# A change to a kernel

A Trainium2 kernel in Tile. Each change is traced through the code before it is run; then its result is given, and at the end why.

## The inputs

From the reference program:

~~~python
D_MODEL = 1024
BATCH = 1
SEQ = 256
DEPTH = 2
EPS = 1e-6
GLA_HEADS = 4
GLA_DK = 128
GLA_DV = 256
GLA_GATE_RANK = 16
GLA_GATE_TAU = 16.0
GLA_CHUNK = 64
GLA_PROJ = GLA_HEADS * (2 * GLA_DK + 2 * GLA_DV) + GLA_GATE_RANK
SWA_HEADS = 16
SWA_KV_HEADS = 4
SWA_GROUP = SWA_HEADS // SWA_KV_HEADS
SWA_HEAD_DIM = 64
SWA_WINDOW = 128
SWA_BLOCK = 128
ROT_DIM = SWA_HEAD_DIM // 4
ROPE_THETA = 500000.0
PEER_HEADS = 8
PEER_N_KEYS = 128
PEER_EXPERTS = PEER_N_KEYS * PEER_N_KEYS
PEER_TOPK = 16
PEER_QDIM = 256
PEER_BLOCK = 128
CHUNK = 64
Q_BLOCK = 128
D_FF = 4 * D_MODEL
A_HEADS = 4
A_DQK = 128
A_DV = D_MODEL // A_HEADS
B_HEADS = 8
B_NOPE = 128
B_ROPE = 64
B_VDIM = D_MODEL // B_HEADS
B_QLORA = 384
B_KVLORA = 256
ROPE_THETA_2 = 10000.0
N_A = DEPTH // 2
N_B = DEPTH - N_A
A_PROJ = A_HEADS * (2 * A_DQK + A_DV) + D_MODEL + 2 * A_HEADS
_drawn_inputs = setup_inputs
def setup_inputs(seed=0):
    out = dict(first_inputs(seed))
    for name, value in second_inputs(seed + 1).items():
        if name != "x":
            out[name + "_2"] = value
    return out
def setup_inputs(seed=0):
    import zlib
    import numpy as np
    out = dict(_drawn_inputs(seed))
    spreads = {}
    factors = {'norm_g': 3.314,
     'gla_b_g2': 4.359,
     'gla_norm_g': 7.062,
     'kv_mod_b': 6.407,
     'kv_norm_g': 8.0,
     'swa_sinks': 8.0,
     'mod_b_2': 2.682,
     'norm_g_2': 3.094,
     'a_head_norm_2': 8.0,
     'b_q_norm_2': 8.0,
     'kv_mod_b_2': 8.0,
     'kv_norm_2': 8.0,
     'kv_lora_norm_2': 8.0}
    for name, (base, spread) in spreads.items():
        noise = np.random.default_rng([zlib.crc32(name.encode()), seed]).standard_normal(out[name].shape)
        drawn = base * np.exp(spread * noise) if base else spread * noise
        out[name] = __import__('jax').numpy.asarray(drawn.astype(out[name].dtype))
    for name, factor in factors.items():
        out[name] = (out[name] * factor).astype(out[name].dtype)
    return out
~~~

## The kernel

This version passes the check below. Parts that the changes do not touch are left out, as marked.

~~~python
from collections import deque
from contextlib import ExitStack
import numpy as np
import concourse.bass as bass
import concourse.tile as tile
from concourse import act_sets, mybir
from concourse._compat import with_exitstack
F32 = mybir.dt.float32
F32R = mybir.dt.float32r
I32 = mybir.dt.int32
U32 = mybir.dt.uint32
AF = mybir.ActivationFunctionType
ALU = mybir.AluOpType
X = mybir.AxisListType.X
PSUM = bass.MemoryType.PSUM
TABLES = {n: i for i, n in enumerate(act_sets.set_names())}
T = 256
D = 1024
KD = D // 128
# ... lines 20 to 41 left out
):
    _cst(_n, _k)
def _constants():
    p = np.arange(128)
    f = np.arange(128)
    out = {}
    out["ident"] = np.eye(128)
    out["iota"] = np.tile(f, (128, 1))
    def rot(head, half):
        r = np.zeros((128, 128))
        for h in range(0, 128, head):
            for d in range(half):
                r[h + d, h + d + half] = -1.0
                r[h + d + half, h + d] = 1.0
        return r.T
    out["rot1"] = rot(64, 8)
    out["rot2"] = rot(64, 32)
    out["cmask"] = (p[:, None] <= f[None, :]) & (p[:, None] // 64 == f[None, :] // 64)
    swa = np.full((128, 384), NEG)
    swa[:, :128][p[:, None] >= f[None, :]] = 0.0
    m = np.arange(256)
    rel = p[:, None] + 128 - m[None, :]
    swa[:, 128:][(rel >= 0) & (rel < 128)] = 0.0
    out["swa"] = swa
    mla = np.full((128, 384), NEG)
    mla[:, :128][p[:, None] // 64 >= f[None, :] // 64] = 0.0
    mla[:, 128:][(128 + p[:, None]) // 64 >= m[None, :] // 64] = 0.0
    out["mla"] = mla
    sel = np.zeros((128, 4, 128))
    for h in range(4):
        sel[32 * h, h, :] = 1.0
    out["sel"] = sel.reshape(128, 512)
    return np.concatenate([out[n] for n in CONST if n != "_n"], 1).astype(np.float32)
def _inv_freqs():
    f = np.float32
    i1 = f(500000.0) ** (-np.arange(0, 16, 2, dtype=f) / f(16))
    i2 = f(10000.0) ** (-np.arange(0, 64, 2, dtype=f) / f(64))
    c1 = np.zeros(128, f)
    c2 = np.zeros(128, f)
    for h in range(0, 128, 64):
        c1[h:h + 8] = i1
        c1[h + 8:h + 16] = i1
        c2[h:h + 32] = i2
        c2[h + 32:h + 64] = i2
    return c1, c2
def _om(w):
    k, n = w.shape
    w = w.reshape(k // 128, 128, n // 128, 128)
    return [w[:, :, j].transpose(1, 0, 2).reshape(128, k) for j in range(n // 128)]
def _kom(w):
    k, n = w.shape
    b = w.reshape(k // 128, 128, n // 128, 128).transpose(1, 0, 2, 3).reshape(128, -1)
    return [b[:, i:i + 1024] for i in range(0, b.shape[1], 1024)]
def _km(w):
    return [w[k:k + 128] for k in range(0, w.shape[0], 128)]
def _pad(w, n):
    return np.concatenate([w, np.zeros((w.shape[0], n - w.shape[1]), w.dtype)], 1)
def _weight_chunks(a):
    c = []
    def zipped(*lists):
        return [x for group in zip(*lists) for x in group]
    w = a["gla_w_in"][0]
    c += zipped(_km(w[:, 2048:3072]), _km(w[:, 1024:2048]))
    c += _om(_pad(w[:, 3072:3088], 128))
    c += zipped(_om(w[:, 512:1024]), _om(w[:, :512]))
    c += _km(a["gla_w_out"][0])
    def peer(l):
        q = a["peer_w_q"][l]
        r = _kom(q[:, :384]) + _kom(q[:, 384:896]) + _om(q[:, 896:])
        u = a["peer_u"][l].reshape(128, 128, 8, 128)
        v = a["peer_v"][l].reshape(128, 128, 1024)
        r += [u[:, j].transpose(2, 1, 0).reshape(128, 1024) for j in range(128)]
        r += [v[:, j] for j in range(128)]
        return r
    c += peer(0)
    kv = a["kv_w"]
    c += _kom(kv)
    heads = []
    for j in range(8):
        lo = 8 * (j // 4) + j % 4
# ... lines 122 to 128 stand in the diff
        w1 = a["ffn_w1_2"][l]
        r = _kom(w1[:, :128 * GROUP])
        w1 = _om(w1)
        w2 = _km(a["ffn_w2_2"][l])
        r += w1[GROUP:LEAD]
        for j in range(32):
            r += w1[j + LEAD:j + LEAD + 1] + [w2[j]]
        return r
    w = a["a_w_in_2"][0]
    kq = [x for h in range(0, 512, 128) for x in (w[:, 512 + h:640 + h], w[:, h:h + 128])]
    c += _kom(np.concatenate([np.repeat(w[:, 3072:3080], 32, axis=1)] + kq[:2], 1))
    c += _km(w[:, 1024:2048])
    c += [x for m in kq[2:] for x in _om(m)]
    og = w[:, 2048:3072].reshape(4, 2, 128, 2, 512).transpose(3, 0, 2, 1, 4)
    c += [og[e, i].reshape(128, 1024) for e in range(2) for i in range(4)]
    c += _km(a["a_w_out_2"][0])
    c += ffn(0)
    wd = a["w_dkv_2"]
    c += _kom(np.concatenate([wd, wd[:, 256:320]], 1))
    c += _kom(a["b_w_qa_2"][0])
    wu = a["w_ukv_2"].reshape(256, 8, 256)
    kn = _om(wu[:, :, :128].reshape(256, 1024))
    c += [np.concatenate(kn[4 * i:4 * i + 4], 1) for i in range(2)]
    c += _km(wu[:, :, 128:].reshape(256, 1024))
    wb = a["b_w_qb_2"][0].reshape(384, 8, 192)
    for j in range(4):
        rope = np.concatenate([wb[:, 2 * j, 128:], wb[:, 2 * j + 1, 128:]], 1)
        c.append(np.concatenate(_om(rope) + _om(wb[:, 2 * j, :128]), 1))
        c += _om(wb[:, 2 * j + 1, :128])
    c += _km(a["b_w_o_2"][0])
    c += ffn(1)
    return c
def _widths():
    full = 1024
    w = [full] * (1 + 4 + 4 + 8 + 8 + 8)
    w += [full] * (16 + 128 + 128)
    w += [full] * (2 + 2 + 8 + 8)
    w += [full] * (16 + 128 + 128)
    w += [full] * (2 + 4 + 4 + 8 + 8 + 8 + 64)
    w += [full] * (3 + 3 + 2 + 2)
    w += [768, 384] * 4
    w += [full] * (8 + 64)
    return w
WIDTHS = _widths()
MOD_ORDER = []
def _mods(base, parts):
    for q in parts:
        MOD_ORDER.extend(range(base + 8 * q, base + 8 * q + 8))
for _k in range(8):
    MOD_ORDER.extend((8 + _k, _k))
_mods(0, (2, 4, 3, 5))
_mods(96, (1, 0))
_mods(48, (1, 0, 2, 4, 3, 5))
_mods(112, (1, 0, 2, 4, 3, 5))
_mods(208, (1, 0))
_mods(160, (1, 0, 2, 4, 3, 5))
def _mod_tiles(a):
    def rows(w):
        return w.T.reshape(-1, 128, D)
    every = [rows(a["mod_w"][0]), rows(a["mod_w"][1]), rows(a["kv_mod_w"]),
             rows(a["mod_w_2"][0]), rows(a["mod_w_2"][1]), rows(a["kv_mod_w_2"])]
    out = np.empty((224, 128, D), np.float32)
    starts = (0, 48, 96, 112, 160, 208)
    where = {n: i for i, n in enumerate(MOD_ORDER)}
    for s, r in zip(starts, every):
        for i in range(r.shape[0]):
            out[where[s + i]] = r[i]
    return out
def _columns(a):
    def col(v):
        return np.asarray(v).reshape(-1, 128).T
    i1, i2 = _inv_freqs()
    g = a["a_b_gates_2"][0]
    parts = {
        "modb": np.concatenate([col(a["mod_b"]), col(a["kv_mod_b"]), col(a["mod_b_2"]),
                                col(a["kv_mod_b_2"])], 1),
        "norm_g": col(a["norm_g"]), "kv_norm_g": col(a["kv_norm_g"]),
        "final_g": col(a["final_norm_g"]), "norm_g2": col(a["norm_g_2"]),
        "kv_norm2": col(a["kv_norm_2"]), "b_g2": col(a["gla_b_g2"]),
        "b_q_norm": col(a["b_q_norm_2"]), "kv_lora": col(a["kv_lora_norm_2"]),
# ... lines 209 to 214 left out
class Stream:
    RAW, HI, LO = 3, 3, 3
    def __init__(self, k, dram):
        self.k, self.nc, self.dram = k, k.nc, dram
        self.off = [0]
        for w in WIDTHS:
            self.off.append(self.off[-1] + 128 * w)
# ... lines 222 to 250 left out
    def next(self, budget=1400, prepare=True):
        i = self.at
        if prepare:
            self.prepare()
            self.k.pump(budget)
        self.at += 1
        return self.hi.pop(i), self.lo.pop(i)
class Region:
    def __init__(self, ap):
        self.ap, self.at, self.tags = ap, 0, {}
    def tile(self, shape, dtype, name=None, tag=None, bufs=1):
        n = int(np.prod(shape[1:]))
        key = tag or name
        if key not in self.tags:
            self.tags[key] = ([self.cut(n) for _ in range(bufs)], [0])
        tiles, at = self.tags[key]
        at[0] += 1
        t = tiles[at[0] % bufs]
        return t if dtype == F32 else t.bitcast(dtype)
# ... lines 270 to 273 left out
class Stats:
    def __init__(self, k, pool, dim, n, dst=None, tag=""):
        self.k, self.pool, self.dim, self.n, self.dst, self.tag = k, pool, dim, n, dst, tag
        self.seen, self.squares, self.ready, self.first = 0, deque(), deque(), True
        self.ss = k.pw([128, T])
    def add(self, src, scale=1.0):
        q = self.pool.tile([128, T], F32, name="sq", tag="sq" + self.tag, bufs=6)
        self.k.nc.scalar.activation(q, src, AF.Square, scale=scale)
        self.squares.append((self.seen, q))
        self.seen += 1
    def pairs(self, lag=0):
        while self.squares and self.squares[0][0] + lag < self.seen:
# ... lines 286 to 294 left out
            self.ready.append((i, q))
# ... lines 296 to 314 left out
class Fold:
    def __init__(self, k, pool, a, b, squares=None, name="xa", second=None, prep=()):
        self.k, self.a, self.second, self.prep = k, a, second, prep
# ... lines 318 to 321 left out
        if second is not None:
            self.stats.append(Stats(k, squares, D, KD, tag="2"))
# ... lines 324 to 329 left out
    def tile(self, d):
        nc, k = self.k.nc, self.k
        hi, lo = (t[:, d, :T] for t in self.x)
        a = self.a[:, d:d + 1]
        nc.scalar.activation(hi, k.x[:, d], AF.Copy, scale=a)
        for i, st in enumerate(self.stats):
            st.add(k.x[:, d], self.second[:, d:d + 1] if i else 1.0)
        self.end()
        self.late = lambda: nc.vector.scalar_tensor_tensor(lo, k.x[:, d], a, hi.bitcast(F32), op0=ALU.mult,
                                                           op1=ALU.subtract)
        if d % 2:
            for st in self.stats:
                st.pairs(2)
        k.prepare(self.prep, d)
# ... lines 344 to 358 left out
class Kernel:
    def __init__(self, ctx, tc, ins, out, dump=None, stop=None):
# ... lines 361 to 364 left out
        self.live = []
        self.later = ExitStack()
        self.dump_to, self.stop = dump or {}, stop
    def pump(self, budget):
        self.credit = min(self.credit + budget, 2 * budget)
        while self.credit > 0 and self.bg:
            cost = next(self.bg[0], None)
# ... lines 372 to 377 left out
        if self.mod_gen is not None:
            self.mod_due += self.mod_rate
            while self.mod_due >= 1 and self.mod_gen is not None:
                self.mod_due -= 1
                if next(self.mod_gen, None) is None:
# ... lines 383 to 385 left out
    def finish_mods(self):
        for _ in self.mod_gen or ():
            pass
        self.mod_gen = None
    def finish(self, gen):
        while gen in self.bg:
            for _ in self.bg[0]:
# ... lines 393 to 405 left out
    def pw(self, shape):
        return self.psum.tile(shape, F32, name="w", tag="w", bufs=4)
    def pacc(self):
        return [self.psum.tile([128, 512], F32, name="acc", tag="acc", bufs=4) for _ in range(4)]
# ... lines 410 to 418 left out
    def linear(self, out, x, chunk, n=KD, at=0):
        wh, wl = chunk
        for k in range(n):
            s = slice((at + k) * 128, (at + k + 1) * 128)
            self.mm3(out, (wh[:, s], wl[:, s]), (x[0][:, k], x[1][:, k]), k == 0, k == n - 1)
    def linears(self, outs, x, each=lambda: None):
        n = len(outs)
        for c in range(n):
            wh, wl = self.w.next()
            for k in range(8 * c // n, (8 * c + 7) // n + 1):
                js = [j for j in range(n) if 8 * c <= k * n + j < 8 * c + 8]
                for ws, xs in ((wh, x[0]), (wl, x[0]), (wh, x[1])):
                    for j in js:
                        i = k * n + j - 8 * c
                        self.nc.tensor.matmul(outs[j], ws[:, i * 128:(i + 1) * 128], xs[:, k],
                                              start=k == 0 and ws is wh and xs is x[0],
                                              stop=k == KD - 1 and xs is x[1], skip_group_check=True)
            each()
    def first_linears(self, outs, f):
        r = []
        left = [len(outs)]
        def each():
            left[0] -= 1
            if left[0] == 1:
                self.w.prepare()
                r.append(f.close())
        self.linears(outs, f.x, each)
        return r[0]
    def accumulate(self, acc, chunk, x, first, last, each=lambda d: None):
# ... lines 448 to 454 left out
    def tokens(self, acc, x, chunk, k, first, last):
        wh, wl = chunk
        for b in range(2):
            t = slice(b * 128, (b + 1) * 128)
            for (xs, ws, f, l) in ((0, 0, first, False), (0, 1, False, False), (1, 0, False, last)):
                for h in range(2):
                    s = slice(h * 512, (h + 1) * 512)
                    self.nc.tensor.matmul(acc[2 * b + h], x[xs][:, k, t], (wh, wl)[ws][:, s],
                                          start=f, stop=l, skip_group_check=True)
    def mods(self, lo, hi, pool, bufs, ahead=2, each=False, c=None):
# ... lines 465 to 477 left out
        for i in range(lo, hi):
# ... lines 479 to 481 left out
            self.nc.vector.scalar_tensor_tensor(t, t, 1.0, self.cact, op0=ALU.mult, op1=ALU.mult,
                                                accum_out=self.modc[:, n:n + 1])
            if each:
                self.nc.vector.tensor_add(self.modc[:, n:n + 1], self.modc[:, n:n + 1], self.col("modb", n))
            elif n % 8 == 7:
                self.nc.vector.tensor_add(self.modc[:, n - 7:n + 1], self.modc[:, n - 7:n + 1],
# ... lines 488 to 508 left out
    def gain(self, pool, sc, g, name):
        a = pool.tile([128, 8], F32, name=name, tag=name)
        self.nc.vector.scalar_tensor_tensor(a, self.modc[:, sc:sc + 8], 1.0, g, op0=ALU.add,
                                            op1=ALU.mult)
        return a
    def pair(self, pool, n, name, bufs=1):
# ... lines 515 to 523 left out
    def normed(self, pool, srcs, r, a, b, name, after=lambda d: None, prep=((0, 3, 3),)):
        nc = self.nc
        h = self.pair(pool, len(srcs), name) if isinstance(name, str) else name
        late = None
        for d, s in enumerate(srcs):
            late = self.normed_tile(pool, s, r, a[:, d:d + 1], None if b is None else b[:, d:d + 1], h, d, late)
            after(d)
            self.prepare(prep, d)
        late()
        return h
# ... lines 534 to 539 left out
    def columns(self, pool, r, name):
        p = self.pw([128, 2, 128])
# ... lines 542 to 563 left out
    def xs(self):
        return [self.x[:, d] for d in range(KD)]
    def split(self, pool, src, shape, name, bufs=2):
# ... lines 567 to 571 left out
    def evacuate(self, acc, dst):
        for i, (a, d) in enumerate(zip(acc, dst)):
            (self.nc.vector.tensor_copy if i % 2 else self.nc.scalar.copy)(d, a)
    def add_gated(self, acc, x, g, a, b, second=None, prep=()):
        self.folds = ExitStack()
        F = self.folds.enter_context(self.tc.tile_pool(name=f"fold{g}", bufs=1, side="right", reuse_waits="tile"))
        f = Fold(self, F, a, b, F, second=second, prep=prep)
        chunk = self.w.next(prepare=False)
        self.w.prepare(-1)
        f.shift()
        def each(d):
            self.nc.vector.scalar_tensor_tensor(self.x[:, d], self.part(acc, d), self.modc[:, g + d:g + d + 1],
# ... lines 584 to 588 left out
    def add_sandwich(self, pool, acc, x, g, gn):
        nc = self.nc
        gg = self.late.tile([128, 8], F32, name="gg", tag="gg")
        nc.vector.tensor_mul(gg, self.modc[:, g:g + 8], gn)
        y = self.late.tile([128, KD, T], F32, name="y", tag="y")
        chunk = self.w.next(prepare=False)
# ... lines 595 to 611 left out
    def refresh(self, s, between=lambda: None):
        y, r, _ = self.sandwich
# ... lines 614 to 617 left out
    def fold(self, pool, a, b, prep=()):
        f = Fold(self, pool, a, b, pool, prep=prep)
# ... lines 620 to 673 left out
    def rotate(self, pool, ps, rot, cos, sin, outs, xs=None):
        nc = self.nc
        if xs is None:
            xs = pool.tile([128, T], F32, name="rx", tag="rx", bufs=3)
            nc.scalar.copy(xs, ps)
        yield
        p = self.pw([128, T])
        nc.tensor.matmul(p, rot, xs, start=True, stop=True)
        t = pool.tile([128, T], F32, name="rt", tag="rt", bufs=2)
        nc.vector.tensor_mul(t, p, sin)
        nc.vector.tensor_mul(xs, xs, cos)
        for part, dst in outs:
            nc.vector.tensor_add(dst[part], xs[part], t[part])
        yield
    def run(self):
        nc, tc, ctx = self.nc, self.tc, self.ctx
        self.wpool = ctx.enter_context(tc.tile_pool(name="wpool", bufs=1))
        self.keep = ctx.enter_context(tc.tile_pool(name="keep", bufs=1))
        self.psum = ctx.enter_context(tc.tile_pool(name="psum", bufs=1, space=PSUM))
# ... lines 693 to 699 left out
        self.modc = self.keep.tile([128, 224], F32, name="modc")
# ... lines 701 to 720 left out
    def step(self):
        for g in list(self.live):
            try:
                next(g)
            except StopIteration:
                self.live.remove(g)
# ... lines 727 to 733 left out
    def head_out(self, o2, h, out, g):
        nc = self.nc
        p = self.pw([128, 2, T])
# ... lines 737 to 747 left out
    def states(self, kd, v, dec, S, width):
        nc = self.nc
        for n in range(3):
            p = self.pw([128, width])
# ... lines 752 to 765 left out
    def gla(self):
        with self.tc.tile_pool(name="gla", bufs=1, reuse_waits="tile") as P:
            self._gla(P)
    def _gla(self, P):
# ... lines 770 to 774 left out
        for _ in range(3):
            next(mods)
        w.load(2)
        self.r = self.rstd(P, self.xs(), D, self.act_c)
        h = self.pair(P, KD, "h")
        og, acc = [self.pw([128, 512]) for _ in range(4)], self.pacc()
        ga = P.tile([128, 8], F32, name="ga")
        for k in range(KD):
            next(mods)
            next(mods)
# ... lines 785 to 787 left out
            nc.vector.scalar_tensor_tensor(ga[:, k:k + 1], self.modc[:, 8 + k:9 + k], 1.0, self.col("norm_g", k),
                                           op0=ALU.add, op1=ALU.mult)
            w.high(2 * k + 1)
            low = self.normed_tile(P, self.x[:, k], self.r, ga[:, k:k + 1], self.modc[:, k:k + 1], h, k,
# ... lines 792 to 795 left out
            self.tokens(og, h, w.next(prepare=False), k, k == 0, k == KD - 1)
# ... lines 797 to 803 left out
            self.tokens(acc, h, w.next(prepare=False), k, k == 0, k == KD - 1)
# ... lines 805 to 840 left out
        def gates(i):
            s = slice(2 * i, 2 * i + 2)
            e1, e2, e3, bb = E1[:, s], E2[:, s], E3[:, s], b[:, s]
            z = self.pw([128, 2, T])
# ... lines 845 to 868 left out
        def head(hd):
# ... lines 870 to 874 left out
            pt = self.pw([128, 2, 128])
            for t in range(2):
                nc.tensor.transpose(pt[:, t], E3[:, hd, t * 128:(t + 1) * 128], self.ident)
            ps = self.pw([128, 2, 128])
# ... lines 879 to 892 left out
            po = self.pw([128, 2, 256])
# ... lines 894 to 906 left out
        acc = self.pacc()
        starts = {1: [gates(0)], 2: [gates(1)], 6: [head(0)], 7: [head(1)], 8: [head(2)], 9: [head(3)]}
        for n in range(19):
            if n == 7:
                self.mod_rate = 1.75
            if n < 9:
                p = self.pw([128, T])
                self.linear(p, h, w.next())
# ... lines 915 to 922 left out
            else:
                i = n - 12
                self.accumulate(acc, w.next(), (oT[0][:, i], oT[1][:, i]), i == 0, False)
            self.live += starts.get(n, [])
            self.step()
        self.finish_mods()
        self.add_gated(acc, (oT[0][:, 7], oT[1][:, 7]), 16, self.gain(P, 32, self.col("norm_g", 8, 8), "ua"),
                       self.modc[:, 24:32], prep=())
    def peer(self, l):
        nc, tc, w = self.nc, self.tc, self.w
        base = 48 * l
        with tc.tile_pool(name=f"peer{l}", bufs=1, reuse_waits="tile") as Q, ExitStack() as first:
            AG = [None, Q.tile([128, 128 - self.NA, T], F32, name="AG")]
            with tc.tile_pool(name=f"peeru{l}", bufs=1, reuse_waits="tile") as P:
                self._peer_u(P, AG, l, base, first)
            with tc.tile_pool(name=f"peerv{l}", bufs=1, reuse_waits="tile") as P:
# ... lines 939 to 941 left out
                for j in range(127):
# ... lines 943 to 947 left out
                    if j == self.NA + 14:
# ... lines 949 to 957 left out
                        if l == 0:
                            scratch = [AG[1][:, i] for i in range(3)]
                            scratch[0] = scratch[0].bitcast(I32)
                            self.bg.append(self.rope("inv1", *self.rotary, scratch))
                    self.accumulate(acc, w.next(), wp.pop(j), j == 0, False)
                self.finish_mods()
                self.tables("natural_log_exp_and_others")
                if l == 0:
                    a = self.gain(P, 104, self.col("kv_norm_g", 0, 8), "na")
                    self.add_gated(acc, wp.pop(127), base + 40, a, self.modc[:, 96:104], prep=((0, 4, 4),))
                else:
                    a = self.gain(P, 120, self.col("norm_g2", 0, 8), "na")
                    nc.vector.tensor_mul(a, a, self.col("final_g", 0, 8))
                    self.add_gated(acc, wp.pop(127), base + 40, a, self.modc[:, 112:120],
                                   root, prep=((0,3,4),))
# ... lines 973 to 975 left out
    def _peer_u(self, P, AG, l, base, front):
# ... lines 977 to 1014 left out
        def topk_head(hd):
# ... lines 1016 to 1029 left out
            for n, (s, b) in enumerate(each):
# ... lines 1031 to 1033 left out
            for n, (s, b) in enumerate(each):
# ... lines 1035 to 1037 left out
            for n, (s, b) in enumerate(each):
                nc.vector.tensor_reduce(IS[:, b, s, hd], eq[:, n], axis=X, op=ALU.add)
            yield 1350
        def topk_end():
# ... lines 1042 to 1055 left out
            for b in range(2):
                p = self.pw([128, 3, 128])
# ... lines 1058 to 1065 left out
        acc = self.pacc()
# ... lines 1067 to 1107 left out
        def query(i, p, r=None):
            q = Z.tile([128, T], F32, "q", bufs=4)
            if r is None:
                nc.scalar.copy(q, p)
            else:
                self.folded(R, p, r, q)
            yield
            ps = self.pw([128, 2, 128])
            for b in range(2):
                nc.tensor.matmul(ps[:, b], q[:, b * 128:(b + 1) * 128], sk[:, i % 2], start=True, stop=True)
            nc.scalar.copy(S[:, :, i // 2, i % 2], ps)
            if i % 2:
                self.bg.append(topk_head(i // 2))
                if i == 15:
                    self.bg.append(TK)
            yield
        TK, PL = topk_end(), place()
        outs = [self.pw([128, T + 2]) for _ in range(3)]
        r = self.first_linears(outs, self.f)
        self.folds.close()
        self.later.close()
        AG[0] = front.enter_context(tc.tile_pool(name=f"first{l}", bufs=1, side="right", reuse_waits="tile")
                                    ).tile([128, self.NA, T], F32, name="AGf")
        def first(d):
            if 0 <= d < 0 + 3:
                self.live.append(query(d - 0, outs[d - 0], r))
                next(self.live[-1])
        self.normed(R, self.xs(), r, a, self.modc[:, base + 24:base + 32], h, first, ((0,1,3),(1,4,6)))
        outs = [b[:, :T] for b in acc]
        self.linears(outs, h)
        for i, p in enumerate(outs):
            self.live.append(query(3 + i, p))
        self.step()
        for i in range(7, 16):
            p = self.pw([128, T])
            if i == 9:
                self.tables("gelu_and_others")
            self.linear(p, h, w.next(1800))
            self.live.append(query(i, p))
            self.step()
        def evac(j, p):
            n = done["tokens"]
            if n < T:
                nc.scalar.activation(self.ag(AG, j)[:, n:], p[:, n:], AF.Gelu)
            if n:
                ge = P.tile([128, T], F32, name="ge", tag="ge", bufs=2)
                nc.scalar.activation(ge[:, :n], p[:, :n], AF.Gelu)
                ag = self.ag(AG, j)
                nc.vector.tensor_mul(ag[:, :n], ag[:, :n], ge[:, :n])
            done["tiles"] = j + 1
        prev = None
        for j in range(128):
            if j == 90:
                self.finish(TK)
            if TK not in self.bg and not self.live and PL is not None:
                if next(PL, None) is None:
                    PL = None
            ch = w.next()
            p = self.pw([128, T])
            self.linear(p, h, ch)
            self.step()
            if prev is not None:
                evac(*prev)
            prev = (j, p)
        evac(*prev)
        for _ in PL or ():
            pass
    def swa(self):
        with self.tc.tile_pool(name="swa", bufs=1, reuse_waits="tile") as P:
            self._swa(P)
    def _swa(self, P):
        nc, w = self.nc, self.w
        rot = self.const("rot1", P)
        mask = self.const("swa", P)
        kz = P.tile([128, 4, T], F32, name="kz")
        nc.gpsimd.memset(kz, 0.0)
        vz = P.tile([128, 4, 2, 128], F32, name="vz")
        nc.gpsimd.memset(vz, 0.0)
        a2 = self.gain(P, 56, self.col("norm_g", 16, 8), "qa")
        f = self.f
# ... lines 1188 to 1194 stand in the diff
        vs = P.tile([128, 2, T], F32, name="vs")
        def keys(i):
            self.folded(P, outs[i], r, ks[:, i])
            yield
            yield from self.rotate(P, None, rot, cos, sin, [(slice(0, 64), kz[:, 2 * i]),
                                                            (slice(64, 128), kz[:, 2 * i + 1])], ks[:, i])
        def values(i):
            self.folded(P, outs[2 + i], r, vs[:, i])
            yield
            p = self.pw([128, 2, 128])
            for b in range(2):
                nc.tensor.transpose(p[:, b], vs[:, i, b * 128:(b + 1) * 128], self.ident)
            for g in range(2):
                c = slice(64 * g, 64 * g + 64)
                nc.scalar.copy(vz[:, 2 * i + g, :, c], p[:, :, c])
            yield
        self.live += [keys(0), keys(1), values(0), values(1)]
        oT = self.pair(P, 8, "oT")
        def attend(j, p):
            q = P.tile([128, T], F32, name="q", tag="q", bufs=4)
            yield from self.rotate(P, p, rot, cos, sin, [(slice(0, 128), q)])
            sm = P.tile([128, 2, 384], F32, name="sm", tag="sm", bufs=4)
            st = P.tile([128, 2, 12], F32, name="st", tag="st", bufs=4)
            kv = 2 * (j // 4)
            heads = (8 * (j // 4) + j % 4, 8 * (j // 4) + j % 4 + 4)
            for e in range(2):
                ps = self.pw([128, 384])
                nc.tensor.matmul(ps[:, 0:128], q[:, 0:128], kz[:, kv + e, 0:128], start=True, stop=True)
                nc.tensor.matmul(ps[:, 128:384], q[:, 128:256], kz[:, kv + e], start=True, stop=True)
                nc.vector.scalar_tensor_tensor(sm[:, e], ps, 0.125, mask, op0=ALU.mult, op1=ALU.add)
            yield from self.softmax(P, sm, st, [self.col("sinks", hd) for hd in heads])
            pT = yield from self.transposed(P, sm)
            po = self.pw([128, T])
            for e in range(2):
                nc.tensor.matmul(po[:, :128], vz[:, kv + e, 0], pT[e][:, 0], start=e == 0, stop=e == 1)
            for e in range(2):
                nc.tensor.matmul(po[:, 128:], vz[:, kv + e, 0], pT[e][:, 1], start=e == 0, stop=False)
# ... lines 1232 to 1251 stand in the diff
                       self.gain(P, 80, self.col("norm_g", 24, 8), "ua"), self.modc[:, 72:80], prep=())
    def softmax(self, P, sm, st, sinks):
        nc = self.nc
        rm = st[:, :, 0:3]
        parts = [(e, b, (slice(0, 128), slice(128, 384))[b]) for e in range(2) for b in range(2)]
        nc.vector.tensor_reduce(rm, sm.rearrange("p e (m k) -> p e m k", m=3), axis=X, op=ALU.max)
        nc.vector.tensor_tensor(rm[:, :, 1:2], rm[:, :, 1:2], rm[:, :, 2:3], op=ALU.max)
        if sinks is not None:
            for e in range(2):
                nc.vector.tensor_scalar(rm[:, e, 0:2], rm[:, e, 0:2], sinks[e], None, op0=ALU.max)
            for e in range(2):
                nc.vector.tensor_scalar(st[:, e, 8:10], rm[:, e, 0:2], sinks[e], -1.0, op0=ALU.subtract,
                                        op1=ALU.mult)
        nc.vector.tensor_scalar(st[:, :, 4:6], rm[:, :, 0:2], -1.0, None, op0=ALU.mult)
        yield
        for e, b, s in parts:
            nc.scalar.activation(sm[:, e, s], sm[:, e, s], AF.Exp, bias=st[:, e, 4 + b:5 + b],
                                 accum_out=st[:, e, 6 + b:7 + b])
        if sinks is not None:
            nc.scalar.activation(st[:, :, 8:10], st[:, :, 8:10], AF.Exp)
            nc.vector.tensor_add(st[:, :, 6:8], st[:, :, 6:8], st[:, :, 8:10])
        nc.vector.reciprocal(st[:, :, 10:12], st[:, :, 6:8])
        yield
        for e, b, s in parts:
            nc.scalar.activation(sm[:, e, s], sm[:, e, s], AF.Copy, scale=st[:, e, 10 + b:11 + b])
        yield
    def transposed(self, P, sm):
        nc, out = self.nc, []
        for e in range(2):
            pt = self.pw([128, 3, 128])
            for m in range(3):
                nc.tensor.transpose(pt[:, m], sm[:, e, m * 128:(m + 1) * 128], self.ident)
            t = P.tile([128, 3, 128], F32, name="pT", tag="pT", bufs=4)
            nc.scalar.copy(t, pt)
            out.append(t)
        yield
        return out
    def final_norm(self):
        for d in range(KD):
            self.nc.vector.scalar_tensor_tensor(self.x[:, d], self.x[:, d], self.col("final_g", d), self.r,
                                                op0=ALU.mult, op1=ALU.mult)
            yield 700
    def mlstm(self):
        with self.tc.tile_pool(name="mlstm", bufs=1, reuse_waits="tile") as P, ExitStack() as later:
            self._mlstm(P, later)
    def _mlstm(self, P, later):
        nc, w = self.nc, self.w
        H = 4
        cmask = self.const("cmask", P)
        sel = self.const("sel", P)
        reset = P.tile([128, 4, 64], F32, name="reset")
        nc.gpsimd.memset(reset, 1.0)
        nc.gpsimd.memset(reset[:, :, 0:1], 0.0)
        low = P.tile([128, 4, 64], F32, name="low")
        nc.gpsimd.memset(low, 0.0)
        nc.gpsimd.memset(low[:, :, 0:1], -3.0e38)
        kd = P.tile([128, H, 2, 2, 128], F32, name="kd")
        nc.gpsimd.memset(kd, 0.0)
        qz = P.tile([128, H, 2, 2, 128], F32, name="qz")
        nc.gpsimd.memset(qz, 0.0)
        v = P.tile([128, 2, H, 258], F32, name="v")
        nc.gpsimd.memset(v[:, :, :, 256:258], 1.0)
        mp = P.tile([128, 5], F32, name="mp")
        nc.gpsimd.memset(mp, 0.0)
        ip = P.tile([128, 4, 64], F32, name="ip")
        fp = P.tile([128, 4, 64], F32, name="fp")
        flat = lambda t: t.rearrange("p c s -> p (c s)")
        ks = P.tile([128, H, T], F32, name="ks")
        qs = P.tile([128, H, T], F32, name="qs")
        A = P.tile([128, 4, 64], F32, name="A")
        B = P.tile([128, 4, 64], F32, name="B")
        rows = P.tile([128, 2, 4, 64], F32, name="rows")
        M, W = rows[:, 0], rows[:, 1]
        three = P.tile([128, 2, 4, 64], F32, name="three")
        wk, fl = three[:, 0], three[:, 1]
        cc = P.tile([128, 3, 2, H], F32, name="cc")
        ss = P.tile([128, H, 2], F32, name="ss")
        rr = P.tile([128, H, 2], F32, name="rr")
        dn = P.tile([128, H, 2], F32, name="dn")
        dec = P.tile([128, H, 4], F32, name="dec")
        def gates():
# ... lines 1333 to 1354 left out
            for i, t in enumerate((A, wk, fl)):
                p = self.pw([128, 2, 128])
# ... lines 1357 to 1360 left out
        def head(hd):
            pb = self.pw([128, 512])
# ... lines 1363 to 1375 left out
            pt = self.pw([128, 2, 128])
            for t in range(2):
                nc.tensor.transpose(pt[:, t], ks[:, hd, t * 128:(t + 1) * 128], self.ident)
            ps = self.pw([128, 2, 128])
# ... lines 1380 to 1393 left out
            po = [self.pw([128, 258]) for _ in range(2)]
# ... lines 1395 to 1419 left out
        outs = [self.pw([128, T + 2]) for _ in range(2)]
        outs += [self.psum.tile([128, 512], F32, name="acc", tag="acc", bufs=4)[:, :T + 2] for _ in range(2)]
# ... lines 1422 to 1442 left out
        h = self.normed(P, self.xs(), r, a, self.modc[:, 112:120], "h", products)
# ... lines 1444 to 1446 left out
        acc = self.pacc()
        for k in range(KD):
            self.tokens(acc, h, w.next(), k, k == 0, k == KD - 1)
            if k == 0:
                self.start_mods(self.mods(186, 200, P, 3, 2, c="c2"), 0.7)
            if k == 1:
                self.live.append(gates())
            self.step()
# ... lines 1455 to 1457 left out
        for n in range(6):
            p = self.pw([128, T])
            self.linear(p, h, w.next())
# ... lines 1461 to 1465 left out
            if n in starts:
                self.live.append(starts.pop(n))
            self.step()
        for e in range(2):
            acc = [self.psum.tile([128, 512], F32, name="acc", tag="acc", bufs=4) for _ in range(2)]
            for c in range(4):
                wh, wl = w.next()
                for kk in range(2):
                    k, s = 2 * c + kk, slice(512 * kk, 512 * kk + 512)
                    for b in range(2):
                        t = slice(b * 128, (b + 1) * 128)
                        for m, (x, y) in enumerate(((0, wh), (0, wl), (1, wh))):
                            nc.tensor.matmul(acc[b], h[x][:, k, t], y[:, s], start=k == 0 and m == 0,
                                             stop=k == KD - 1 and m == 2, skip_group_check=True)
                self.step()
# ... lines 1481 to 1484 left out
            self.live += [gated(2 * e), gated(2 * e + 1)]
        acc = self.pacc()
        for i in range(7):
            self.accumulate(acc, w.next(), (oT[0][:, i], oT[1][:, i]), i == 0, False)
            self.step()
        assert not self.live
        self.finish_mods()
        self.add_sandwich(P, acc, (oT[0][:, 7], oT[1][:, 7]), 112 + 16, self.col("norm_g2", 8, 8))
    def ffn(self, l):
        nc, w = self.nc, self.w
        base = 112 + 48 * l
        with self.tc.tile_pool(name=f"ffn{l}", bufs=1, reuse_waits="tile") as P:
            a = self.gain(P, base + 32, self.col("norm_g2", 32 * l + 16, 8), "fa")
            f = self.fold(P, a, self.modc[:, base + 24:base + 32], ((1,4,6),))
            def square(p):
# ... lines 1500 to 1505 left out
                y.append((h, l))
# ... lines 1507 to 1509 left out
            outs = [self.pw([128, T + 2]) for _ in range(3)]
            outs.append(self.psum.tile([128, 512], F32, name="acc", tag="acc", bufs=4)[:, :T + 2])
            r = self.first_linears(outs, f)
            y = deque()
            def linear():
                p = self.pw([128, T + 2])
                self.linear(p, f.x, w.next())
                return p
            live = [square(p) for p in outs]
            for n in (0, 1, 0, 0):
                next(live[n])
            w.prepare()
            for n in (1, 1, 2, 3, 2, 3, 2, 3):
                next(live[n])
            def up():
                p = linear()
                w.high(w.at + w.HI)
                up = square(p)
                next(up)
                next(up)
                return up
            for j in range(31):
# ... lines 1532 to 1537 left out
                chunk = w.next()
                if j + LEAD < 32:
                    next(last)
# ... lines 1541 to 1543 left out
            if l == 1:
                self.sandwich[2](5, 6, 7)
                for i, d in enumerate((0, 2, 4, 6)):
# ... lines 1547 to 1549 left out
    def mla(self):
        with self.tc.tile_pool(name="mla", bufs=1, reuse_waits="tile") as P:
            self._mla(P)
    def _mla(self, P):
# ... lines 1554 to 1559 left out
        a2 = self.gain(P, 168, self.col("norm_g2", 32, 8), "qa")
        f = self.fold(P, a1, self.modc[:, 208:216], ())
# ... lines 1562 to 1564 left out
        f2 = Fold(self, P, a2, self.modc[:, 160:168], name="xb", prep=())
# ... lines 1566 to 1572 left out
        outs2 = [self.pw([128, T + 2]) for _ in range(2)] + banks[3:]
# ... lines 1574 to 1585 left out
        self.live.append(parts())
        self.linears(outs2, f2.x, self.step)
# ... lines 1588 to 1592 left out
        for i in range(2):
            ch = w.next()
            for j in range(2):
                p = self.psum.tile([128, 2, T], F32, name="acc", tag="acc", bufs=4)
                for e in range(2):
                    self.linear(p[:, e], cn, ch, 2, 4 * j + 2 * e)
                k = 4 * i + 2 * j
                nc.vector.tensor_tensor(kn[:, k:k + 2], p, rk[:, None, :].to_broadcast([128, 2, T]), op=ALU.mult)
            self.step()
        for j in range(3):
            self.folded(P, outs2[j], r, qa[:, j])
# ... lines 1604 to 1608 left out
        acc = self.pacc()
        for k in range(2):
            self.tokens(acc, cn, w.next(), k, k == 0, k == 1)
# ... lines 1612 to 1615 left out
        def attend(j, p, q2):
            qr = P.tile([128, T], F32, name="qr", tag="qr", bufs=3)
            yield from self.rotate(P, p, rot, cos, sin, [(slice(0, 128), qr)])
            sm = P.tile([128, 2, 384], F32, name="sm", tag="sm", bufs=4)
            st = P.tile([128, 2, 12], F32, name="st", tag="st", bufs=4)
            for e in range(2):
                hd = 2 * j + e
                ps = self.pw([128, 384])
                nc.tensor.matmul(ps[:, 0:128], q2[:, e, 0:128], kn[:, hd, 0:128], start=True, stop=False)
                nc.tensor.matmul(ps[:, 0:128], qr[:, 0:128], kr[:, e, 0:128], start=False, stop=True)
                nc.tensor.matmul(ps[:, 128:384], q2[:, e, 128:256], kn[:, hd], start=True, stop=False)
                nc.tensor.matmul(ps[:, 128:384], qr[:, 128:256], kr[:, e], start=False, stop=True)
                for b, s in enumerate((slice(0, 128), slice(128, 384))):
                    nc.vector.scalar_tensor_tensor(sm[:, e, s], ps[:, s], rqc[:, b:b + 1], mask[:, s],
                                                   op0=ALU.mult, op1=ALU.add)
            yield from self.softmax(P, sm, st, None)
            pT = yield from self.transposed(P, sm)
            for e in range(2):
                hd = 2 * j + e
                s = slice(hd * 128, (hd + 1) * 128)
                po = self.pw([128, T])
                nc.tensor.matmul(po[:, :128], v[:, 0, s], pT[e][:, 0], start=True, stop=True)
                nc.tensor.matmul(po[:, 128:], v[:, 0, s], pT[e][:, 1], start=True, stop=False)
                nc.tensor.matmul(po[:, 128:], v[:, 1, s], pT[e][:, 2], start=False, stop=True)
                nc.scalar.copy(oT[0][:, hd], po)
                nc.vector.tensor_sub(oT[1][:, hd], po, oT[0][:, hd].bitcast(F32))
            yield
        for j in range(4):
            q2 = P.tile([128, 2, T], F32, name="q2", tag="q2", bufs=3)
            ch = w.next()
            pr = self.pw([128, T])
            self.linear(pr, qn, ch, 3, 0)
            p = self.pw([128, T])
            self.linear(p, qn, ch, 3, 3)
            self.live.append(attend(j, pr, q2))
            self.step()
# ... lines 1652 to 1654 left out
            p = self.pw([128, T])
            self.linear(p, qn, w.next(), 3, 0)
# ... lines 1657 to 1660 left out
            self.step()
        acc = self.pacc()
        for j in range(7):
            self.accumulate(acc, w.next(), (oT[0][:, j], oT[1][:, j]), j == 0, False)
            self.step()
        assert not self.live
# ... lines 1667 to 1697 left out
~~~

## The check

Each version is built for the chip and then run in the instruction-level simulator with its race detector on. The run must end, and the outputs must be finite and agree with the reference within bounds. A version can fail by a data race, a semaphore race, a deadlock, NaN or inf, wrong values, a read of memory that it has not written, or a refusal by the build. The simulator fills memory that was never written with NaN and refuses most reads of bytes that still belong to an earlier tile. Tile gives a tile its slot at its first write; tiles of one tag take their slots in the order in which the code first writes them, while other ready work may be reordered; a deadlock over slots is found when the kernel is built.

## Change 1, to the kernel above

~~~diff
--- before.py
+++ after.py
@@ -122,7 +122,7 @@
         heads += [lo, lo + 4]
     wq = a["swa_w_q"][0].reshape(D, 16, 64)[:, heads].reshape(D, D)
     wo = a["swa_w_out"][0].reshape(16, 64, D)[heads].reshape(D, D)
-    c += _kom(wq[:, :256]) + _om(wq[:, 256:])
+    c += _kom(wq[:, :384]) + _om(wq[:, 384:])
     c += _km(wo)
     c += peer(1)
     def ffn(l):
@@ -1188,7 +1188,7 @@
         outs = [self.pw([128, T + 2]) for _ in range(3)]
         outs.append(self.psum.tile([128, 512], F32, name="acc", tag="acc", bufs=4)[:, :T + 2])
         r = self.first_linears(outs, f)
-        h = self.normed(P, self.xs(), r, a2, self.modc[:, 48:56], "h")
+        h = self.normed(P, self.xs(), r, a2, self.modc[:, 48:56], "h", prep=((0,1,3),(1,4,6)))
         self.folds.close()
         cos, sin = self.rotary
         ks = P.tile([128, 2, T], F32, name="ks")
@@ -1232,20 +1232,23 @@
                 nc.tensor.matmul(po[:, 128:], vz[:, kv + e, 1], pT[e][:, 2], start=False, stop=e == 1)
             nc.scalar.copy(oT[0][:, j], po)
             nc.vector.tensor_sub(oT[1][:, j], po, oT[0][:, j].bitcast(F32))
-            yield
-        outs2 = [self.psum.tile([128, T], F32, name="acc", tag="acc", bufs=4) for _ in range(2)]
+        outs2 = [self.psum.tile([128, T], F32, name="acc", tag="acc", bufs=4) for _ in range(3)]
         self.linears(outs2, h, self.step)
-        self.live += [attend(j, p) for j, p in enumerate(outs2)]
+        self.live += [attend(j, p) for j, p in enumerate(outs2[:2])]
         self.step()
+        self.step()
+        p = outs2[2]
         acc = self.pacc()
-        for n in range(2, 15):
+        for n in range(3, 15):
             if n < 8:
-                p = self.pw([128, T])
-                self.linear(p, h, w.next())
-                self.live.append(attend(n, p))
+                q = self.pw([128, T])
+                self.linear(q, h, w.next())
             else:
                 i = n - 8
                 self.accumulate(acc, w.next(), (oT[0][:, i], oT[1][:, i]), i == 0, False)
+            if n < 9:
+                self.live.append(attend(n - 1, p))
+                p = q
             self.step()
         assert not self.live
         self.add_gated(acc, (oT[0][:, 7], oT[1][:, 7]), 48 + 16,
~~~

### Trace

1. The hunks in order:
 - `_weight_chunks`: the SWA query weights become `_kom(wq[:, :384]) + _om(wq[:, 384:])`, a change of DRAM chunk contents.
 - `normed` in `_swa`: it gains `prep=((0,1,3),(1,4,6))`, which touches the weight stream's split tiles.
 - The end of `attend`: the last `yield` goes.
 - `outs2`: three tiles of PSUM tag `acc` (bufs=4) instead of two, with `linears` over three outputs.
 - After `linears`: only `outs2[:2]` go live, then there are two `step()` calls, and `p = outs2[2]`.
 - The loop runs `range(3, 15)`; `q` takes the new projection from tag `w` (bufs=4); `attend(n - 1, p)` is appended for `n < 9`, then `p = q`.

2. Chunk count and widths. `wq[:, :384]` has 8*3 = 24 blocks of 128 columns, so `_kom` yields 3 chunks of 1024. `_om(wq[:, 384:])` yields 640/128 = 5. The total is 8; before it was 2 + 6 = 8. `_widths` has `2 + 2 + 8 + 8` full chunks for kv and SWA, still right. Consumption is 3 in `linears`, 5 for n = 3..7, 7 accumulates for n = 8..14 and one in `add_gated`, which is 16. The stream stays aligned.

3. Does `linears` with n=3 index correctly?
 - c=0: k in range(0, 3). For k=0 and 1, j=0,1,2; for k=2, j=0,1 (i = 6, 7).
 - c=1: k in range(2, 6). k=2 takes j=2 at i = 8-8 = 0; k=5 takes j=0 at i=7.
 - c=2: k in range(5, 8). k=5 takes j=1,2 at i=0,1; k=7 takes all three at i=5,6,7.
 
 Each (k, j) occurs once, matching `_kom`'s k-major block order. `start` is true only on the first product at k=0, and `stop` only at k=7 on the last. Each output is its own bank-padded tile, so the Trainium skill's rule that a start clears has_written bits across a whole bank harms no other output. Columns 256:384 are tile j=2, and `_om(wq[:, 384:])` begins with tile 3, used at n=3. The head order agrees.

4. Is there an `acc` slot for the third output? `outs[3]` from `first_linears` holds one slot until `values(1)` reads `outs[3]` in the first `self.step`. That step comes after chunk 0 has already written all three `outs2` tiles. So 1 + 3 = 4 slots are needed, and bufs=4 supplies exactly that. The older `acc` tiles belong to the previous gated sum, whose reads through `self.part(acc, d)` precede this code. The slots fit without waiting on a later reader.

5. The next `pacc()` takes four `acc` tiles, first written by `accumulate` at n=8. `outs2[0]` and `outs2[1]` are read by `nc.scalar.copy(xs, ps)` in the first step after `linears`. `outs2[2]` is read when `attend(2, p)` gets its first step at n=3. All four slots have their last readers before n=8 in code order, so no cycle arises here.

6. Trips of `attend`, counted by its yields: s1 copy; s2 rotation; s3 scores and maxima; s4 exponentials; s5 scaling; s6 transposes; s7 `po` and the writes to `oT`. With the last `yield` gone, s7 ends in StopIteration and `step` removes it. It remains a generator because of its `yield from` lines.
 - attend(0), attend(1): s1 and s2 in the two extra steps, s3 at n=3, s7 at n=7.
 - attend(2): appended at n=3, s7 at n=9.
 - attend(j), j≥2: s1 at n=j+1, s7 at n=j+7.
 - attend(7): appended at n=8 (`n < 9` holds), s7 at n=14.

7. Is any `oT` column read before it is written? `accumulate` for column i runs at n=i+8, before that trip's `step`. Columns 0 and 1 are written at n=7 and read at 8 and 9. Column 2 is written at n=9 and read at 10; column 6 is written at n=13 and read at 14. Column 7 is written in the step of n=14 and read by `add_gated`. Every write precedes its read by at least one step. `assert not self.live` also holds: with the old `yield`, attend(7) would still be live, so the removal is what makes it fit.

8. The names `p` and `q`. At n=3, `q` is projection 3, attend(2) receives `outs2[2]`, then `p` is projection 3. At n=7, attend(6) receives projection 6. At n=8 no `q` is made, attend(7) receives projection 7, and `p = q` is harmless. `attend` takes `p` as an argument and has its own `q`, so the generator binds the right tile.

9. Can tag `w` deadlock with the one-trip delay? At n=5, `linear` writes projection 5 while projection 4 awaits attend(4)'s s1, which is last in the step's list. Two of four slots are held. The older generators run first: s3 takes two `ps` tiles, s2 one rotation tile, and later s6 two `pt` and s7 one `po`. Each is filled and read within its own step, one after another, so two free slots suffice. Their readers write SBUF tiles whose previous holders were read earlier in code. Slots come from a free pool, so nothing here must reuse the held slot. The peer loop's `prev = (j, p)` likewise holds a projection across the next `linear` and `step`.

10. SBUF tags of `attend`. `sm` lives s3 to s6: at n=6 attends 0 and 1 are at s6, 2 at s4, 3 at s3, four tiles for bufs=4. In steady state the s6 reader runs before the new s3 writer. `pT` has two tiles per attend and bufs=4: attends 0 and 1 together hold four at n=6, and from attend(2) on s7 of one precedes s6 of the next within the step. `q` lives s2 to s3. `rx` lives s1 to s2: at most two or three with bufs=3. No cycle.

11. Are `kz` and `vz` complete before scores? `linears` now steps three times: `keys` folds, idles, then writes `kz` in the third; `values` writes `vz` in the second. Scores first run at n=3. The three `outs` on tag `w` are released by the first step's `folded`, before the rotation tiles are needed.

12. The new `prep`. The body of `prepare` is left out, so its slot use cannot be traced line by line. What is printed: `_peer_u` calls `normed` with the same `((0,1,3),(1,4,6))` directly after `first_linears`, then `linears` on full-width chunks, the same stream position relative to `at`. Here too chunks 0 and 1 after `at` are full width and next to be consumed. The print shows no conflict, but it leaves some uncertainty.

13. Weighing: the riskiest new accesses are the third `acc` tile, closed by the count 1 + 3 = 4, and the read of `oT` column i at n=i+8, closed by s7 at n=i+7. The hidden preparation order is the only residual doubt. The forecast is that the version passes.

Verdict before the run: it passes the check (chance of passing: 90 in 100).

### Result

The version passed the check.

## Why change 1 passed

A near version read memory that it had not written, or went out of bounds:

~~~text
RuntimeError: Attempt to read data for sbuf tensor oTh_12734 (id: 1615) accessed memory that's potentially conflicting with
  - AG_1469 (line 935, id: 223)
~~~

From that version to this one:

~~~diff
--- before.py
+++ after.py
@@ -1237,4 +1237,5 @@
         self.live += [attend(j, p) for j, p in enumerate(outs2[:2])]
         self.step()
+        self.step()
         p = outs2[2]
         acc = self.pacc()
~~~

The point that the added step decides is column 0 of `oT`; columns 2 to 6 have the same margin of one trip, but do not depend on that step. `attend` runs in seven resumptions: two end in `rotate`, three in `softmax`, one in `transposed`. The seventh writes `nc.scalar.copy(oT[0][:, j], po)`. `self.accumulate(acc, w.next(), (oT[0][:, i], oT[1][:, i]), i == 0, False)` takes column 0 at n=8, before that trip's `self.step()`.

With two `self.step()` calls ahead of the loop, `attend(0)` has resumptions 1 and 2 there and 3 to 7 at n=3 to 7. Column 0 is written at n=7, one trip before its read.

The near version lacks one `self.step()`. Resumption 7 of `attend(0)` then falls in the step of n=8, after the accumulate has been issued. Its message names a read of `oTh_12734` on bytes conflicting with `AG_1469`, allocated by `AG = [None, Q.tile(` in `peer`. The column had not been written, so its bytes still counted as the earlier tile's. The message names neither column nor reader; column 0 and the n=8 accumulate are likely, since every other column is written in time in both versions.

The rule comes from the check: most reads of bytes that still belong to an earlier tile are refused, this one among them. Code order decides it: a read issued before its writer has no write to depend on.

The trace in hindsight. The forecast was right. Step 7 decided it, with the resumption count of step 6. One step is false: step 13's "closed by s7 at n=i+7" does not hold for column 1. `attend(1)` finishes at n=7, not 8, as step 6 had it, so column 1 has two trips of margin. Step 12 rested on the left-out body of `prepare` and on the likeness to `_peer_u`; the pass settles that the new `prep` works here in the simulator, not on a chip. The near version's fault is absent: the passing version has the second step.

To carry over. When a change shifts generator starts or steps in a software pipeline, count each generator's resumptions to its final write and compare that trip with the consumer's, noting whether the read is issued before or after that trip's step.
